# A change to a kernel

A Trainium2 kernel in Tile for eight cores. Each change is traced through the code before it is run; then its result is given, and at the end why.

## The inputs

From the reference program:

~~~python
D_MODEL = 1024
BATCH = 1
SEQ = 512
DEPTH = 1
HEAD_DIM = 64
NSA_HEADS = 8
NSA_KV_HEADS = 2
NSA_GROUP = NSA_HEADS // NSA_KV_HEADS
SB_HEADS = 8
CMP_LEN = 32
CMP_STRIDE = 16
CMP_HIDDEN = 256
SEL_LEN = 64
SEL_TOPK = 4
WINDOW = 512
Q_BLOCK = 128
N_BUCKETS = 32
MAX_DISTANCE = 128
D_FF = 4 * D_MODEL
EPS = 1e-6
NEG = -1e30
FORCE_BONUS = 1e4
NSA_Q_W = NSA_HEADS * HEAD_DIM
NSA_KV_W = NSA_KV_HEADS * HEAD_DIM
SB_W = SB_HEADS * HEAD_DIM
SPLITS = (NSA_Q_W, 6 * NSA_KV_W, 3 * NSA_HEADS, 3 * SB_W, 2 * D_MODEL)
IN_COLS = sum(SPLITS)
kernel_name = 'hybrid_nsa_stickbreaking_block'
_drawn_inputs = setup_float32
def setup_float32(seed: int = 0) -> dict:
    key = jax.random.key(0)
    ks = jax.random.split(key, 20)
    def nrm(k, shape, scale):
        return jax.random.normal(k, shape, jnp.float32) * scale
    flat_in = CMP_LEN * HEAD_DIM
    return {
        'x': nrm(ks[0], (BATCH, SEQ, D_MODEL), 1.0),
        'norm_attn': 1.0 + nrm(ks[1], (DEPTH, D_MODEL), 0.1),
        'w_in': nrm(ks[2], (DEPTH, D_MODEL, IN_COLS), D_MODEL ** -0.5),
        'rel_bias': nrm(ks[3], (N_BUCKETS, NSA_HEADS), 0.5),
        'cmp_k_pe': nrm(ks[4], (DEPTH, CMP_LEN, HEAD_DIM), 0.1),
        'cmp_k_w1': nrm(ks[5], (DEPTH, flat_in, CMP_HIDDEN), flat_in ** -0.5),
        'cmp_k_b1': nrm(ks[6], (DEPTH, CMP_HIDDEN), 0.02),
        'cmp_k_w2': nrm(ks[7], (DEPTH, CMP_HIDDEN, HEAD_DIM), CMP_HIDDEN ** -0.5),
        'cmp_v_pe': nrm(ks[8], (DEPTH, CMP_LEN, HEAD_DIM), 0.1),
        'cmp_v_w1': nrm(ks[9], (DEPTH, flat_in, CMP_HIDDEN), flat_in ** -0.5),
        'cmp_v_b1': nrm(ks[10], (DEPTH, CMP_HIDDEN), 0.02),
        'cmp_v_w2': nrm(ks[11], (DEPTH, CMP_HIDDEN, HEAD_DIM), CMP_HIDDEN ** -0.5),
        'w_up_nsa': nrm(ks[12], (DEPTH, NSA_Q_W, D_MODEL), NSA_Q_W ** -0.5),
        'w_up_sb': nrm(ks[13], (DEPTH, SB_W, D_MODEL), SB_W ** -0.5),
        'w_out': nrm(ks[14], (DEPTH, D_MODEL, D_MODEL), D_MODEL ** -0.5),
        'norm_mlp': 1.0 + nrm(ks[15], (DEPTH, D_MODEL), 0.1),
        'w_ff1': nrm(ks[16], (DEPTH, D_MODEL, D_FF), D_MODEL ** -0.5),
        'w_ff2': nrm(ks[17], (DEPTH, D_FF, D_MODEL), D_FF ** -0.5),
        'norm_final': 1.0 + nrm(ks[18], (D_MODEL,), 0.1),
    }
def setup_float32(seed=0):
    import zlib
    import numpy as np
    out = dict(_drawn_inputs(seed))
    spreads = {}
    factors = {'cmp_k_pe': 24.838, 'cmp_k_b1': 64.0, 'cmp_v_pe': 3.828, 'cmp_v_b1': 8.0}
    for name, (base, spread) in spreads.items():
        noise = np.random.default_rng([zlib.crc32(name.encode()), seed]).standard_normal(out[name].shape)
        drawn = base * np.exp(spread * noise) if base else spread * noise
        out[name] = __import__('jax').numpy.asarray(drawn.astype(out[name].dtype))
    for name, factor in factors.items():
        out[name] = (out[name] * factor).astype(out[name].dtype)
    return out
def setup_inputs():
    return {k: jnp.asarray(v).astype(jnp.bfloat16) for k, v in setup_float32(0).items()}
~~~

## The kernel

This version passes the check below. Parts that the changes do not touch are left out, as marked.

~~~python
import math
import numpy as np
import ml_dtypes
import concourse.bass as bass
from concourse import mybir
BF = mybir.dt.bfloat16
F32 = mybir.dt.float32
ALU = mybir.AluOpType
ACTF = mybir.ActivationFunctionType
AX = mybir.AxisListType
NEG = -1e30
GROUPS = [list(range(8))]
# ... lines 13 to 22 left out
def _constants():
    p = np.arange(128)[:, None]
    f = np.arange(128)[None, :]
    ident = (p == f).astype(np.float32)
# ... lines 27 to 39 left out
    own = (p % 16 == f[:, 0:16] % 16).astype(np.float32)
# ... lines 41 to 67 left out
        self.tc, self.engine = tc, engine
# ... lines 69 to 73 left out
def kernel(tc, ins, outs):
# ... lines 75 to 86 left out
    V = InOrder(tc, nc.vector)
    S = InOrder(tc, nc.scalar)
    T = InOrder(tc, nc.tensor)
    G = nc.gpsimd
    with tc.sbuf_pool(name="sb", bufs=1) as sb, tc.psum_pool(name="ps", bufs=8) as ps, \
            tc.tile_pool(name="dr", bufs=1, space=bass.MemoryType.DRAM) as dr:
        def bank(name="bank"):
            return ps.tile([128, 512], F32, name=name, tag="bank")
        imp_mine = sb.tile([128, 32], F32, name="imp_mine")
        imp_all = sb.tile([128, 8, 32], F32, name="imp_all")
        gm_mine = [sb.tile([128, 8, 64], BF, name="gm_mine%d" % j) for j in range(2)]
        gm_all = [sb.tile([128, 8, 64], BF, name="gm_all%d" % j) for j in range(2)]
        rq_mine = sb.tile([16, 4], F32, name="rq_mine")
        rq_all = sb.tile([128, 4], F32, name="rq_all")
        o_mine = sb.tile([128, 8, 64], BF, name="o_mine")
        o_all = sb.tile([128, 8, 64], BF, name="o_all")
        o_sb = sb.tile([128, 8, 64], BF, name="o_sb")
        ob_all = sb.tile([128, 8, 64], BF, name="ob_all")
        h2_mine = [[sb.tile([128, 4, 32], BF, name="h2_mine%d%d" % (c, h)) for h in range(2)] for c in range(2)]
        h2_all = [[sb.tile([128, 8, 4, 32], BF, name="h2_all%d%d" % (c, h)) for h in range(2)] for c in range(2)]
        y_mine = [sb.tile([128, 1024], BF, name="y_mine%d" % u) for u in range(4)]
        y_all = [sb.tile([128, 1024], BF, name="y_all%d" % u) for u in range(4)]
        out_mine = [sb.tile([64, 256], BF, name="out_mine%d" % u) for u in range(4)]
        out_all = [sb.tile([64, 8, 256], BF, name="out_all%d" % u) for u in range(4)]
        idn = sb.tile([128, 128], BF, name="idn")
        cb = sb.tile([128, 512], BF, name="cb")
        cend = sb.tile([128, 332], BF, name="cend")
        x_sb = [sb.tile([128, 1024], BF, name="x_sb%d" % t_) for t_ in range(4)]
# ... lines 115 to 129 left out
        mhalf = sb.tile([128, 1], F32, name="mhalf")
        zt = sb.tile([128, 512], BF, name="zt")
# ... lines 132 to 135 left out
        w_qv = sb.tile([128, 8, 128], BF, name="w_qv")
# ... lines 137 to 139 left out
        w_g = sb.tile([128, 8, 256], BF, name="w_g")
        Q = InOrder(tc, nc.sync)
        Q.dma_start(out=x_sb[0][:], in_=x_d[0:128, :])
        S.dma_start(out=x_sb[1][:], in_=x_d[128:256, :])
        Q.dma_start(out=idn[:], in_=id_d[:, :])
        Q.dma_start(out=x_sb[2][:], in_=x_d[256:384, :])
        Q.dma_start(out=x_sb[3][:], in_=x_d[384:512, :])
        Q.dma_start(out=oh[:], in_=oh_d[:, :])
        G.dma_start(out=rel[0:32, :], in_=ins["rel_bias"][:, bass.ds(pid, 1)])
        small = nc.allow_non_contiguous_dma(reason="small vectors")
        with small:
            Q.dma_start(out=g_at[:], in_=ins["norm_attn"][0].rearrange("(k p) -> p k", p=128))
        Q.dma_start(out=pe[:, 0:64], in_=ins["cmp_k_pe"][0])
        Q.dma_start(out=pe[:, 64:128], in_=ins["cmp_v_pe"][0])
        Q.dma_start(out=w_kc[:], in_=w_d[:, :, bass.ds(grp * 64 + 512, 64)])
        Q.dma_start(out=w_qv[:, :, 0:64], in_=w_d[:, :, bass.ds(pid * 64, 64)])
        Q.dma_start(out=w_qv[:, :, 64:128], in_=w_d[:, :, bass.ds(grp * 64 + 640, 64)])
        Q.dma_start(out=w1[0][:], in_=ins["cmp_k_w1"][0].rearrange("(i d) n -> d i n", d=128))
        Q.dma_start(out=w2[:, 0, :, :], in_=ins["cmp_k_w2"][0].rearrange("(h p) d -> p h d", p=128))
        Q.dma_start(out=w_k[:, :, 0:64], in_=w_d[:, :, bass.ds(grp * 64 + 1024, 64)])
        Q.dma_start(out=w_k[:, :, 64:128], in_=w_d[:, :, bass.ds(grp * 64 + 768, 64)])
        def load_middle():
            with nc.allow_non_contiguous_dma(reason="small vectors"):
                Q.dma_start(out=b1[:, 0, :], in_=ins["cmp_k_b1"][0].rearrange("(h p) -> p h", p=128))
# ... lines 164 to 175 left out
        def load_v(q, ev=None):
            if ev is not None:
                G.tensor_copy(w1[1][0:1, q * 8, 0:1], ev)
            Q.dma_start(out=w1[1][:, q * 8:q * 8 + 8, :],
                        in_=ins["cmp_v_w1"][0, q * 1024:q * 1024 + 1024].rearrange("(i d) n -> d i n", d=128))
            if q == 0:
                return
            with nc.allow_non_contiguous_dma(reason="small vectors"):
# ... lines 184 to 206 stand in the diff
                Q.dma_start(out=w_o[q - 4][:], in_=wo[(q - 4) // 2, (q - 4) % 2])
            elif q < 10:
                if ev is not None:
                    G.tensor_copy(w_f1[h][0:1, 0, 0:1], ev)
                for hh in range(2):
                    Q.dma_start(out=w_f1[h][:, 2 * hh:2 * hh + 2, :], in_=f1[h][:, hh])
            else:
                if ev is not None:
                    G.tensor_copy(w_f2[h][0:1, 0, 0:1], ev)
                Q.dma_start(out=w_f2[h][:], in_=f2[:, h * 2:h * 2 + 2, :])
        def load_consts():
            Q.dma_start(out=cend[:], in_=ce_d[:, :])
            with nc.allow_non_contiguous_dma(reason="small vectors"):
                Q.dma_start(out=g_mlp[:], in_=ins["norm_mlp"][0].rearrange("(k p) -> p k", p=128))
        def load_tail():
            for c in range(2):
                for hf in range(2):
                    lo = c * 64 + hf * 32
                    Q.dma_start(out=x_own[lo:lo + 32, :],
                                in_=x_d[bass.ds(pid * 64 + c * 32, 32), hf * 512:hf * 512 + 512])
        def load_final():
            Q.dma_start(out=g_fin[:],
                        in_=ins["norm_final"].rearrange("(q n) -> q n", q=4).unsqueeze(0).to_broadcast([16, 4, 256]))
        ident = idn[:]
        negtri = cb[:, 0:128]
        negones = cb[:, 128:256]
        msb = cb[:, 256:384]
        flip = cb[:, 384:512]
        own, unit, pairu = cf[:, 0:16], cf[:, 16:20], cf[:, 20:84]
        tie, okm, bonus = cf[:, 84:148], cf[:, 148:180], cf[:, 180:212]
# ... lines 237 to 248 stand in the diff
            junk = sb.tile([128, 1024], BF, name="junk")
            junk2 = sb.tile([128, 1024], BF, name="junk2")
            diag = sb.tile([128, 4, 128], BF, name="diag")
            g_atf = sb.tile([128, 8], F32, name="g_atf")
            hT2 = [sb.tile([128, 2, 512], BF, name="hT%d" % q) for q in range(4)]
            hT = [hT2[k // 2][:, k % 2, :] for k in range(8)]
            def warm(rhs, n=1):
                w_ = bank("warm")
                c_ = min(512, rhs.shape[-1])
                for _ in range(n):
                    T.matmul(w_[:, 0:c_], zt[:, 0:128], rhs[:, 0:c_], start=True, stop=True)
            warm(zt[:], 7)
            def sumsq(ti):
                if ti % 2 == 0:
                    S.activation(junk[:], x_sb[ti][:], ACTF.Square, accum_out=ss[:, ti:ti + 1])
                else:
                    V.scalar_tensor_tensor(junk2[:], x_sb[ti][:], 1.0, x_sb[ti][:], ALU.mult, ALU.mult,
                                           accum_out=ss[:, ti:ti + 1])
            def power(u):
                p_ = slice(2 * u, 2 * u + 2)
                V.tensor_scalar(rs[:, p_], ss[:, p_], 1.0 / 1024, 1e-6, ALU.mult, ALU.add)
# ... lines 270 to 276 stand in the diff
            sumsq(3)
            def diagonal(ti):
                if ti < 2:
                    S.activation(diag[:, ti, :], ident, ACTF.Copy, scale=rs[:, ti:ti + 1])
                    return
                V.tensor_scalar(diag[:, ti, :], ident, rs[:, ti:ti + 1], None, ALU.mult)
            def transposes(ti):
                c_ = (ti % 2) * 128
                for k in range(8):
                    T.matmul(hT_ps[ti // 2][k // 2][:, (k % 2) * 256 + c_:(k % 2) * 256 + c_ + 128],
                             x_sb[ti][:, k * 128:(k + 1) * 128], diag[:, ti, :], start=True, stop=True)
            def evict(u):
                h_ = slice(u * 256, u * 256 + 256)
                for q in range(4):
                    src = hT_ps[u][q][:].rearrange("p (k t) -> p k t", k=2)
                    if q % 2 == 1:
                        for k in range(2):
                            S.activation(hT2[q][:, k, h_], src[:, k, :], ACTF.Copy, scale=g_atf[:, 2 * q + k:2 * q + k + 1])
                    else:
                        V.tensor_tensor(hT2[q][:, :, h_], src,
                                        g_atf[:, 2 * q:2 * q + 2].unsqueeze(2).to_broadcast([128, 2, 256]), ALU.mult)
            tab_sb = sb.tile([128, 8], BF, name="tab_sb")
# ... lines 299 to 304 stand in the diff
            load_middle()
            BT = sb.tile([128, 256], BF, name="BT")
            BR = sb.tile([128, 256], BF, name="BR")
            BcT = sb.tile([31, 512], BF, name="BcT")
            th = tab_d[:].tensor
            base = tab_d[:].offset
# ... lines 311 to 319 stand in the diff
            V.tensor_copy(g_atf[:], g_at[:])
            diagonal(2)
            diagonal(3)
            def proj(w, lo, n):
                b = bank()
                for k in range(8):
                    T.matmul(b[0:n, :], w[:, k, lo:lo + n], hT[k], start=(k == 0), stop=(k == 7))
# ... lines 327 to 332 left out
            ka = [[bank("ka%d%d" % (u, a)) for a in range(2)] for u in range(2)]
            for v in range(2):
                G.memset(kx[v][64:128, 511:512], 0.0)
            def kvc(u):
                h_ = slice(u * 256, u * 256 + 256)
                for k in range(8):
                    for a in range(2):
                        T.matmul(ka[u][a][64 * a:64 * a + 64, 0:256], w_kc[:, k, :], hT[k][:, h_],
                                 start=(k == 0), stop=(k == 7), tile_position=(0, 64 * a))
            kvc(0)
            pep = bank()
            for v in range(2):
                for a in range(2):
                    T.matmul(pep[64 * a:64 * a + 64, 64 * v:64 * v + 32], pe[:, 64 * v:64 * v + 64], ident[0:32, a:32 + a],
                             start=True, stop=True, tile_position=(0, 64 * a), skip_group_check=True)
# ... lines 348 to 362 stand in the diff
                for h in range(2):
                    for i in range(16):
                        T.matmul(hv[:, h, :], w1[v][:, i, h * 128:h * 128 + 128], kx[v][:, 2 * i:2 * i + 16 * 32 + 1:16],
                                 start=(i == 0), stop=(i == 15))
                return hv
            def hidden_act(v, hv):
                bt = sb.tile([128, 2, 1], F32, name="bt%d" % v)
                V.tensor_tensor(bt[:], hv[:, :, 32:33], b1[:, v, :].unsqueeze(2), ALU.add)
                hx = sb.tile([128, 2, 31], F32, name="hx%d" % v)
                V.tensor_tensor(hx[:], hv[:, :, 0:31], bt[:].to_broadcast([128, 2, 31]), ALU.add)
                h3 = sb.tile([128, 2, 31], F32, name="h3%d" % v)
                V.tensor_tensor(h3[:], hx[:], hx[:], ALU.mult)
                V.tensor_scalar(h3[:], h3[:], 0.044715, 1.0, ALU.mult, ALU.add)
                V.tensor_tensor(h3[:], h3[:], hx[:], ALU.mult)
                S.activation(h3[:], h3[:], ACTF.Tanh, scale=math.sqrt(2.0 / math.pi))
                hid = sb.tile([128, 2, 31], BF, name="hid%d" % v)
# ... lines 379 to 385 stand in the diff
            part(kb, w_k, 0, 4)
            kc = sb.tile([64, 31], BF, name="kc")
            vc = sb.tile([31, 64], BF, name="vc")
            cs = bank("cs")
            csv = cs[:].rearrange("p (a c) -> p a c", a=4)
            for ti in range(4):
                T.matmul(csv[:, ti, 0:31], BcT[:, ti * 128:(ti + 1) * 128], flip[0:31, 97:128], start=(ti == 0), stop=False,
                         skip_group_check=True)
            b = bank()
            for h in range(2):
                T.matmul(b[0:64, 0:31], w2[:, 0, h, :], hid_k[:, h, :], start=(h == 0), stop=(h == 1))
            V.tensor_scalar(kc[:], b[0:64, 0:31], 0.5, None, ALU.mult)
            S.activation(kx[1][0:64, 0:512], qb[64:128, :], ACTF.Copy)
            part(kb, w_k, 4, 6)
            VA = sb.tile([128, 4, 3, 65], BF, name="VA")
            G.memset(VA[:, :, :, 64:65], 1.0)
            gt = sb.tile([128, 4, 3], F32, name="gt")
            vb = {}
            def values_mm(ti):
                b = vb[ti] = bank()
                for k in range(8):
                    T.matmul(b[:, 0:195], hT[k][:, ti * 128:(ti + 1) * 128], w_v[:, k, :], start=(k == 0), stop=(k == 7))
            def values_act(ti):
                b = vb[ti]
                src = b[:, 0:192].rearrange("p (v d) -> p v d", v=3)
                if ti < 2:
                    S.activation(VA[:, ti, :, 0:64], src, ACTF.Copy)
                    S.activation(gt[:, ti, :], b[:, 192:195], ACTF.Copy)
                else:
                    V.tensor_copy(VA[:, ti, :, 0:64], src)
                    V.tensor_copy(gt[:, ti, :], b[:, 192:195])
            V.tensor_copy(QS[0:64, :], QW[0:64, :])
            V.tensor_copy(kx[1][64:128, 0:511], qb[64:128, 1:512])
            for ti in range(4):
                T.matmul(csv[:, ti, 0:31], QW[0:64, ti * 128:(ti + 1) * 128], kc[:], start=False, stop=True,
                         skip_group_check=True)
            part(kb, w_k, 6, 8)
            BRp = bank()
            T.matmul(BRp[:, 0:128], BT[:, 128:256], flip, start=True, stop=True)
            T.matmul(BRp[:, 128:256], BT[:, 0:128], flip, start=True, stop=True)
            sbb = bank("sbb")
            part(sbb, w_sb, 0, 4)
# ... lines 428 to 431 left out
            V.tensor_tensor(ce[:, :, 0:31], csv[:, :, 0:31], cm[:].unsqueeze(2).to_broadcast([128, 4, 31]), ALU.subtract)
            S.activation(ce[:, :, 0:31], ce[:, :, 0:31], ACTF.Exp)
            S.activation(KS[0:64, :], kb[64:128, :], ACTF.Copy)
            S.activation(BR[:], BRp[:, 0:256], ACTF.Copy)
            S.activation(KW[0:64, :], kb[0:64, :], ACTF.Copy)
# ... lines 437 to 440 left out
            V.tensor_reduce(cz[:], ce[:, :, 0:31], AX.X, ALU.add)
            V.tensor_reduce(imu[:], ce4, AX.X, ALU.add)
            V.reciprocal(cz[:], cz[:])
            V.tensor_tensor(imu[:, :, 1:8], imu[:, :, 1:8], ce4[:, :, 0:7, 3], ALU.add)
            V.memset(cz[0:31, 0:1], 0.0)
            V.tensor_tensor(im, imu[:], cz[:].unsqueeze(2).to_broadcast([128, 4, 8]), ALU.mult)
            inc_imp = cc.remote_dma_broadcast_einops(imp_all[:], imp_mine[:], remote_sem=s_imp, repeat="R p c -> S p R c")
            load_v(1, imp_mine[0:1, 0:1])
            load_g()
# ... lines 450 to 459 stand in the diff
                out = []
                for ti in range(4):
                    n = (ti + 1) * 128
                    b = bank()
                    T.matmul(b[:, 0:n], Q[0:64, ti * 128:n], K[0:64, 0:n], start=True, stop=True, skip_group_check=True)
                    out.append((b, n))
                for b, n in out:
                    m = min(256, n)
                    T.matmul(b[:, n - m:n], ident, BR[:, 256 - m:256], start=False, stop=True, skip_group_check=True)
# ... lines 469 to 473 left out
            part(sbb, w_sb, 4, 8)
# ... lines 475 to 477 left out
            S.activation(gth[0:1, 0:1], mhalf[0:1, :], ACTF.Softplus)
            qsb = sb.tile([64, 512], BF, name="qsb")
            ksb = sb.tile([64, 512], BF, name="ksb")
            S.activation(qsb[:], sbb[0:64, :], ACTF.Copy, scale=0.125)
            S.activation(ksb[:], sbb[64:128, :], ACTF.Copy)
            zb = [bank("z%d" % j) for j in range(4)]
            sp = [sb.tile([128, 512 - 128 * j], BF, name="sp%d" % j) for j in range(4)]
            for j in range(4):
                T.matmul(zb[j][:, 0:512 - 128 * j], ksb[:, j * 128:(j + 1) * 128], qsb[:, j * 128:512], start=True, stop=True,
                         skip_group_check=True)
            for j in range(4):
                T.matmul(zb[j][:, 0:128], ident, msb, start=False, stop=True, skip_group_check=True)
                S.activation(sp[j][:], zb[j][:, 0:512 - 128 * j], ACTF.Softplus)
            values_mm(0)
            values_mm(1)
            aa = []
            for j in range(4):
                n = 512 - 128 * j
                T.matmul(zb[j][:, 0:n], negtri, sp[j][:], start=False, stop=True, skip_group_check=True)
                for jj in range(j + 1, 4):
                    T.matmul(zb[j][:, (jj - j) * 128:n], negones, sp[jj][:], start=False, stop=True,
                             skip_group_check=True)
                a_ = sb.tile([128, n], BF, name="aa%d" % j)
                S.activation(a_[:], zb[j][:, 0:n], ACTF.Exp)
                aa.append(a_)
            mwb = bank("mwb")
            for ti in range(4):
                T.matmul(mwb[64:65, ti * 128:(ti + 1) * 128], mw[:, ti:ti + 1], ident, start=True, stop=True)
            cc.wait_inc(s_imp, inc_imp, acquire=[imp_all[:]])
# ... lines 507 to 512 left out
            V.tensor_tensor(sc[:], sc[:], bonus, ALU.add)
            sc4 = sc[:].rearrange("p (a n) -> p a n", a=4)
            df = sb.tile([128, 4, 8, 8], F32, name="df")
            V.tensor_tensor(df[:], sc4.unsqueeze(2).to_broadcast([128, 4, 8, 8]),
                            sc4.unsqueeze(3).to_broadcast([128, 4, 8, 8]), ALU.subtract)
            V.tensor_tensor(df[:], df[:],
                            tie.rearrange("p (n m) -> p n m", n=8).unsqueeze(1).to_broadcast([128, 4, 8, 8]), ALU.is_gt)
            rk = sb.tile([128, 4, 8], F32, name="rk")
            V.tensor_reduce(rk[:], df[:], AX.X, ALU.add)
            mx = sb.tile([128, 4, 33], BF, name="mx")
            G.memset(mx[:, :, 32:33], 0.0)
            V.tensor_scalar(mx[:, :, 0:8], rk[:], 3.5, NEG, ALU.is_gt, ALU.mult)
            G.memset(mx[:, :, 8:32], 0.0)
            V.tensor_tensor(bm[:], bm[:], mx[:, :, 0:8], ALU.add)
# ... lines 527 to 529 left out
            b = bank()
            for ti in range(4):
                T.matmul(b[64:97, ti * 128:(ti + 1) * 128], mx[:, ti, :], ident, start=True, stop=True)
            V.tensor_copy(QS[64:97, :], b[64:97, :])
            load_late(4, QS[64:65, 0:1])
            load_late(5)
            load_late(6)
            values_act(0)
            values_act(1)
            def tpass(Q, K, kk, name):
                out = []
                for j in range(4):
                    n = 512 - 128 * j
                    m = min(256, n)
                    b = bank()
                    T.matmul(b[:, 0:n], K[0:kk, j * 128:(j + 1) * 128], Q[0:kk, j * 128:512], start=True, stop=True,
                             skip_group_check=True)
                    T.matmul(b[:, 0:m], flip, BT[:, 0:m], start=False, stop=True, skip_group_check=True)
                    p_ = sb.tile([128, n], BF, name="%s%d" % (name, j))
                    S.activation(p_[:], b[:, 0:n], ACTF.Exp)
                    out.append(p_)
                return out
            def pv(P, Vt, name):
                o = bank(name)
                ov = o[:].rearrange("p (a c) -> p a c", a=4)
                for ti in range(4):
                    for j in range(ti + 1):
                        T.matmul(ov[:, ti, 0:65], P[j][:, (ti - j) * 128:(ti - j + 1) * 128], Vt[:, j, :],
                                 start=(j == 0), stop=(j == ti))
                return ov
            PW = tpass(QW, KW, 65, "pw")
            PS = tpass(QS, KS, 97, "psl")
# ... lines 562 to 572 stand in the diff
            pT = sb.tile([31, 512], BF, name="pT")
            S.activation(pT[:], b[0:31, :], ACTF.Copy)
            vcb = bank()
            for h in range(2):
                T.matmul(vcb[0:31, 0:64], hid_v[:, h, :], w2[:, 1, h, :], start=(h == 0), stop=(h == 1))
            V.tensor_scalar(vc[:], vcb[0:31, 0:64], 0.5, None, ALU.mult)
            ow = pv(PW, VA[:, :, 1, :], "ow")
# ... lines 580 to 598 stand in the diff
            onb = [sb.tile([128, 64], BF, name="onb%d" % ti) for ti in range(4)]
            V.reciprocal(rz[:, :, 1:2], ow[:, :, 64:65])
            V.tensor_tensor(cg[:, :, 2:3], cg[:, :, 2:3], rz[:, :, 1:2], ALU.mult)
            V.tensor_tensor(on[:], ow[:, :, 0:64], cg[:, :, 2:3].to_broadcast([128, 4, 64]), ALU.mult)
            V.reciprocal(rz[:, :, 0:1], os_[:, :, 64:65])
            V.tensor_tensor(cg[:, :, 1:2], cg[:, :, 1:2], rz[:, :, 0:1], ALU.mult)
# ... lines 605 to 636 stand in the diff
            for j in range(2):
                cc.wait_inc(s_gm[j], inc_gm[j], acquire=[gm_all[j][:]])
                V.tensor_tensor(m1[j][:], gm_all[j][:, 4:8, :], u1[j][:, 0:256].rearrange("p (m t) -> p m t", m=4), ALU.mult)
                V.tensor_tensor(m0[j][:], gm_all[j][:, 0:4, :], u0[j][:, 0:256].rearrange("p (m t) -> p m t", m=4), ALU.mult)
                V.tensor_tensor(mixT[j][:], m0[j][:], m1[j][:], ALU.add)
            x2h = sb.tile([128, 512], BF, name="x2h")
            x2l = sb.tile([128, 512], BF, name="x2l")
            sq = sb.tile([128, 2], F32, name="sq")
            squ = sb.tile([128, 4], F32, name="squ")
            xp = [bank("xp%d" % a) for a in range(2)]
            tb = [bank("h2t%d" % a) for a in range(2)]
            inc_h2 = [[0, 0], [0, 0]]
            g4 = g_mlp[:].rearrange("p (h a q) -> p a h q", h=2, a=2)
# ... lines 650 to 658 stand in the diff
                                lo = 64 * c + 32 * hf
# ... lines 660 to 678 stand in the diff
                ca = slice(a * 256, a * 256 + 256)
                V.tensor_tensor(x2l[:, ca], xp[a][:, 0:256], x2h[:, ca], ALU.subtract)
                S.activation(junk[:, ca], xp[a][:, 0:256], ACTF.Square, accum_out=sq[:, a:a + 1])
            load_late(10, h2_mine[1][1][0:1, 0, 0:1])
# ... lines 683 to 701 stand in the diff
                fb = [bank("fb%d" % mm) for mm in range(2)]
                for h in range(2):
                    cc.wait_inc(s_h2[2 * c + h], inc_h2[c][h], acquire=[h2_all[c][h][:]])
                    for mm in range(2):
                        for m in (2 * mm, 2 * mm + 1):
                            for k in range(4 * h, 4 * h + 4):
                                T.matmul(fb[mm][:, (m % 2) * 256:(m % 2) * 256 + 256], w_f1[h][:, k % 4, m * 128:(m + 1) * 128],
                                         h2_all[c][h][:, :, k % 4, :], start=(k == 0 and m % 2 == 0), stop=(k == 7 and m % 2 == 1), skip_group_check=True)
                for mm in range(2):
                    b = fb[mm]
                    S.activation(rl[mm][:], b[:], ACTF.Relu)
                    for m in (2 * mm, 2 * mm + 1):
                        o_ = (m % 2) * 256
# ... lines 715 to 722 stand in the diff
            cc.wait_inc(s_rq, inc_rq, acquire=[rq_all[:]])
            def ff2(u, lo, hi, evict):
                b = bank()
                for m in range(4):
                    T.matmul(b[:, 0:hi - lo], act[u // 2][:, m, u % 2].rearrange("p r i -> p (r i)"),
                             w_f2[m // 2][:, m % 2, lo:hi], start=(m == 0), stop=(m == 3))
                if evict is S:
# ... lines 730 to 756 stand in the diff
                send(u)
            ff2(2, 0, 512, S)
            reduce(0)
# ... lines 760 to 778 stand in the diff
~~~

## The check

Each version is built for the chip and then run in the instruction-level simulator with its race detector on. The run must end, and the outputs must be finite and agree with the reference within bounds. A version can fail by a data race, a semaphore race, a deadlock, NaN or inf, wrong values, a read of memory that it has not written, or a refusal by the build. The simulator fills memory that was never written with NaN and refuses most reads of bytes that still belong to an earlier tile. Tile gives a tile its slot at its first write; tiles of one tag take their slots in the order in which the code first writes them, while other ready work may be reordered; a deadlock over slots is found when the kernel is built.

## Change 1, to the kernel above

~~~diff
--- before.py
+++ after.py
@@ -184,23 +184,23 @@
                 Q.dma_start(out=b1[:, 1, :], in_=ins["cmp_v_b1"][0].rearrange("(h p) -> p h", p=128))
             Q.dma_start(out=w2[:, 1, :, :], in_=ins["cmp_v_w2"][0].rearrange("(h p) d -> p h d", p=128))
         G.memset(KW[64:65, :], 1.0)
-        w_up = [sb.tile([128, 4, 1024], BF, name="w_up%d" % q) for q in range(2)]
+        w_u = [[sb.tile([128, 2, 1024], BF, name="w_u%d%d" % (n_, a)) for a in range(2)] for n_ in range(2)]
         w_o = [sb.tile([128, 2, 1024], BF, name="w_o%d" % q) for q in range(4)]
         w_f1 = [sb.tile([128, 4, 512], BF, name="w_f1%d" % q) for q in range(2)]
         w_f2 = [sb.tile([128, 2, 1024], BF, name="w_f2%d" % q) for q in range(2)]
         def load_g():
             Q.dma_start(out=w_g[:], in_=w_d[:, :, bass.ds(pid * 256 + 2840, 256)])
         def load_late(q, ev=None):
-            un = ins["w_up_nsa"][0].rearrange("(r d) n -> d r n", d=64)
-            us = ins["w_up_sb"][0].rearrange("(r d) n -> d r n", d=64)
+            un = ins["w_up_nsa"][0].rearrange("(k p) n -> p k n", p=128)
+            us = ins["w_up_sb"][0].rearrange("(k p) n -> p k n", p=128)
             wo = ins["w_out"][0].rearrange("(a r j p) n -> j a p r n", a=2, r=2, j=2)
             f1 = ins["w_ff1"][0].rearrange("(h a q p) n -> a p h q n", h=2, a=2, q=2)
             f2 = ins["w_ff2"][0].rearrange("(k p) n -> p k n", p=128)
             h = q % 2
             if q < 2:
-                Q.dma_start(out=w_up[h][64:128, :, :], in_=us[:, h * 4:h * 4 + 4, :])
+                Q.dma_start(out=w_u[1][h][:], in_=us[:, h * 2:h * 2 + 2, :])
             elif q < 4:
-                Q.dma_start(out=w_up[h][0:64, :, :], in_=un[:, h * 4:h * 4 + 4, :])
+                Q.dma_start(out=w_u[0][h][:], in_=un[:, h * 2:h * 2 + 2, :])
             elif q < 8:
                 if ev is not None:
                     G.tensor_copy(w_o[q - 4][0:1, 0, 0:1], ev)
@@ -237,12 +237,13 @@
         coll = tc.collective(
             replica_groups=GROUPS,
             shared_outs=[t_[:] for t_ in [imp_all, rq_all] + gm_all + h2_all[0] + h2_all[1] + y_all + out_all]
-            + [o_all[0:64], ob_all[64:128]],
-            sems=18,
+            + [o_all[:], ob_all[:]],
+            sems=20,
         )
         with coll as cc:
             s_imp, s_o, s_ob, s_rq = cc.sems[0:4]
             s_gm = cc.sems[16:18]
+            s_yb, s_outb = cc.sems[18:20]
             s_h2, s_y, s_out = cc.sems[4:8], cc.sems[8:12], cc.sems[12:16]
             ss = sb.tile([128, 4], F32, name="ss")
             rs = sb.tile([128, 4], F32, name="rs")
@@ -270,7 +271,7 @@
                 G.tensor_tensor(rs[:, p_], rs[:, p_], mhalf[:].to_broadcast([128, 2]), ALU.pow)
             sumsq(0)
             sumsq(1)
-            warm(x_sb[0][:], 3)
+            warm(x_sb[0][:], 2)
             warm(x_sb[1][:], 2)
             power(0)
             sumsq(2)
@@ -299,6 +300,9 @@
             tp = bank()
             for q in range(8):
                 T.matmul(tp[:, q:q + 1], oh[:, q::8], rel[:, :], start=True, stop=True)
+            hT_ps = [[bank("hTp%d%d" % (u, q)) for q in range(4)] for u in range(2)]
+            diagonal(0)
+            diagonal(1)
             S.activation(tab_sb[:], tp[:, 0:8], ACTF.Copy)
             tab_d = dr.tile([1, 1024], BF, name="tab_d")
             Q.dma_start(out=tab_d[:].rearrange("o (p q) -> (o p) q", q=8), in_=tab_sb[:])
@@ -311,9 +315,6 @@
             Q.dma_start(out=BT[:], in_=bass.AP(th, base + 511 - 127, [[1, 128], [1, 256]]))
             Q.dma_start(out=BcT[:], in_=bass.AP(th, base, [[16, 31], [1, 512]]))
             load_rest()
-            hT_ps = [[bank("hTp%d%d" % (u, q)) for q in range(4)] for u in range(2)]
-            diagonal(0)
-            diagonal(1)
             transposes(0)
             transposes(1)
             power(1)
@@ -348,15 +349,20 @@
             for v in range(2):
                 V.tensor_copy(kx[v][:, 512:544], pep[:, 64 * v:64 * v + 32])
             V.tensor_copy(kx[0][64:128, 0:255], ka[0][1][64:128, 1:256])
+            qb = bank("qb")
+            def qv(u):
+                h_ = slice(u * 256, u * 256 + 256)
+                for k in range(8):
+                    T.matmul(qb[:, h_], w_qv[:, k, :], hT[k][:, h_], start=(k == 0), stop=(k == 7), skip_group_check=True)
+            qv(0)
             kvc(1)
             S.activation(kx[0][0:64, 0:256], ka[0][0][0:64, 0:256], ACTF.Copy)
             S.activation(kx[0][0:64, 256:512], ka[1][0][0:64, 0:256], ACTF.Copy)
             V.tensor_copy(kx[0][64:128, 255:511], ka[1][1][64:128, 0:256])
-            qb = bank("qb")
+            qv(1)
             def part(b, w, k0, k1, lo=0, n=128):
                 for k in range(k0, k1):
                     T.matmul(b[0:n, :], w[:, k, lo:lo + n], hT[k], start=(k == 0), stop=(k == 7))
-            part(qb, w_qv, 0, 4)
             def hidden_mm(v):
                 hp = bank("hidp%d" % v)
                 hv = hp[:, 0:66].rearrange("p (h c) -> p h c", h=2)
@@ -379,7 +385,6 @@
                 V.scalar_tensor_tensor(hid[:], h3[:], 1.0, hx[:], ALU.add, ALU.mult)
                 return hid
             hv_k = hidden_mm(0)
-            part(qb, w_qv, 4, 8)
             hid_k = hidden_act(0, hv_k)
             S.activation(QW[0:64, :], qb[0:64, :], ACTF.Copy, scale=0.125)
             kb = bank("kb")
@@ -450,10 +455,10 @@
             for q in range(4):
                 load_late(q)
             load_tail()
-            gth = sb.tile([128, 512], F32, name="gth")
+            load_consts()
+            gth = sb.tile([1, 4], F32, name="gth")
             def gate(m, b):
-                S.activation(gth[:], b[:], ACTF.Tanh, scale=0.5)
-                S.activation(gm_mine[m][:], gth[:].rearrange("p (s t) -> p s t", s=8), ACTF.Copy, scale=0.5, bias=0.5)
+                S.activation(gm_mine[m][:], b[:].rearrange("p (s t) -> p s t", s=8), ACTF.Sigmoid)
                 return cc.remote_dma_broadcast_einops(gm_all[m][:], gm_mine[m][:], remote_sem=s_gm[m],
                                                       rearrange="R p S t -> S p R t")
             def rowpass(Q, K):
@@ -562,11 +567,13 @@
             cpb = sb.tile([128, 4, 31], BF, name="cpb")
             V.tensor_tensor(cpb[:], ce[:, :, 0:31], cz[:].unsqueeze(2).to_broadcast([128, 4, 31]), ALU.mult)
             hid_v = hidden_act(1, hv_v)
+            S.activation(gth[0:1, 1:2], mhalf[0:1, :], ACTF.Sigmoid)
             values_mm(2)
             values_mm(3)
             values_act(2)
             values_act(3)
-            S.activation(gt[:], gt[:], ACTF.Tanh, scale=0.5)
+            cg = sb.tile([128, 4, 3], F32, name="cg")
+            S.activation(cg[:], gt[:], ACTF.Sigmoid)
             b = bank()
             for ti in range(4):
                 T.matmul(b[0:31, ti * 128:(ti + 1) * 128], cpb[:, ti, :], ident, start=True, stop=True)
@@ -580,19 +587,18 @@
             os_ = pv(PS, VA[:, :, 2, :], "os")
             ob = bank("osb")
             for j in range(4):
-                T.matmul(ob[64:128, j * 128:512], VA[:, j, 0, 0:64], aa[j][:], start=(j == 0), stop=True,
-                         skip_group_check=True)
-            S.activation(o_sb[64:128, :, :].rearrange("p s t -> p (s t)"), ob[64:128, :], ACTF.Copy)
-            inc_ob = cc.remote_dma_broadcast_einops(ob_all[64:128], o_sb[64:128], remote_sem=s_ob, rearrange="R p S t -> S p R t")
-            load_late(7, o_sb[64:65, 0, 0:1])
+                for a in range(2):
+                    T.matmul(ob[64 * a:64 * a + 64, j * 128:512], VA[:, j, 0, 0:64], aa[j][:], start=(j == 0), stop=True,
+                             tile_position=(0, 64 * a), skip_group_check=True)
+            S.activation(o_sb[:].rearrange("p s t -> p (s t)"), ob[:], ACTF.Copy)
+            inc_ob = cc.remote_dma_broadcast_einops(ob_all[:], o_sb[:], remote_sem=s_ob, rearrange="R p S t -> S p R t")
+            load_late(7, o_sb[0:1, 0, 0:1])
             oc = bank("oc")
             ocv = oc[:].rearrange("p (a c) -> p a c", a=4)
             for ti in range(4):
                 T.matmul(ocv[:, ti, 0:64], pT[:, ti * 128:(ti + 1) * 128], vc[:], start=True, stop=True)
             gb = bank("gb0")
             part(gb, w_g, 0, 4)
-            cg = sb.tile([128, 4, 3], F32, name="cg")
-            V.tensor_scalar(cg[:], gt[:], 1.0, 0.5, ALU.add, ALU.mult)
             rz = sb.tile([128, 4, 2], F32, name="rz")
             on = sb.tile([128, 4, 64], F32, name="on")
             on2 = sb.tile([128, 4, 64], F32, name="on2")
@@ -605,32 +611,36 @@
             V.tensor_tensor(on2[:], ocv[:, :, 0:64], cg[:, :, 0:1].to_broadcast([128, 4, 64]), ALU.mult)
             V.tensor_tensor(on[:], on[:], on2[:], ALU.add)
             part(gb, w_g, 4, 8)
-            inc_gm = [gate(0, gb)]
             for ti in range(4):
                 V.scalar_tensor_tensor(onb[ti][:], os_[:, ti, 0:64], cg[:, ti, 1:2], on[:, ti, :], ALU.mult, ALU.add)
             ot = [bank("ot%d" % u) for u in range(2)]
             for ti in range(4):
-                T.matmul(ot[ti // 2][0:64, (ti % 2) * 128:(ti % 2) * 128 + 128], onb[ti][:], ident, start=True, stop=True)
-            gb = bank("gb1")
-            part(gb, w_g, 0, 8, 128)
-            om = o_mine[0:64, :, :].rearrange("p s t -> p (s t)")
-            S.activation(om[:, 0:256], ot[0][0:64, 0:256], ACTF.Copy)
-            V.tensor_copy(om[:, 256:512], ot[1][0:64, 0:256])
-            inc_o = cc.remote_dma_broadcast_einops(o_all[0:64], o_mine[0:64], remote_sem=s_o, rearrange="R p S t -> S p R t")
-            load_consts()
-            inc_gm.append(gate(1, gb))
+                for a in range(2):
+                    T.matmul(ot[ti // 2][64 * a:64 * a + 64, (ti % 2) * 128:(ti % 2) * 128 + 128], onb[ti][:], ident,
+                             start=True, stop=True, tile_position=(0, 64 * a), skip_group_check=True)
+            gb1 = bank("gb1")
+            part(gb1, w_g, 0, 8, 128)
+            om = o_mine[:].rearrange("p s t -> p (s t)")
+            S.activation(om[:, 0:256], ot[0][:, 0:256], ACTF.Copy)
+            V.tensor_copy(om[:, 256:512], ot[1][:, 0:256])
+            inc_o = cc.remote_dma_broadcast_einops(o_all[:], o_mine[:], remote_sem=s_o, rearrange="R p S t -> S p R t")
+            inc_gm = [gate(0, gb), gate(1, gb1)]
             load_late(8, gm_mine[1][0:1, 0, 0:1])
             load_late(9)
             u1 = [bank("u1%d" % j) for j in range(2)]
             u0 = [bank("u0%d" % j) for j in range(2)]
-            for ub, p0, src, s_, inc in ((u1, 64, ob_all, s_ob, inc_ob), (u0, 0, o_all, s_o, inc_o)):
-                cc.wait_inc(s_, inc, acquire=[src[p0:p0 + 64]])
-                for j in range(2):
+            for ub, w_, src, s_, inc in ((u1, w_u[1], ob_all, s_ob, inc_ob), (u0, w_u[0], o_all, s_o, inc_o)):
+                cc.wait_inc(s_, inc, acquire=[src[:]])
+                for sw in range(2):
+                    warm(zt[:, 0:64])
                     for r2 in range(4):
-                        m = 2 * r2 + j
-                        for r in range(8):
-                            T.matmul(ub[j][:, r2 * 64:r2 * 64 + 64], w_up[r // 4][p0:p0 + 64, r % 4, m * 128:(m + 1) * 128],
-                                     src[p0:p0 + 64, r, :], start=(r == 0), stop=(r == 7))
+                        for a in range(4):
+                            for j in range(2):
+                                p0 = 64 * (j ^ sw)
+                                m = 2 * r2 + j
+                                T.matmul(ub[j][:, r2 * 64:r2 * 64 + 64], w_[a // 2][p0:p0 + 64, a % 2, m * 128:(m + 1) * 128],
+                                         src[p0:p0 + 64, 2 * a + (j ^ sw), :], start=(sw == 0 and r2 == 0 and a == 0),
+                                         stop=(sw == 1 and a == 3), skip_group_check=True)
             m1 = [sb.tile([128, 4, 64], F32, name="m1%d" % q) for q in range(2)]
             m0 = [sb.tile([128, 4, 64], F32, name="m0%d" % q) for q in range(2)]
             mixT = [sb.tile([128, 4, 64], BF, name="mixT%d" % q) for q in range(2)]
@@ -650,9 +660,21 @@
             for a in range(2):
                 ca = slice(a * 256, a * 256 + 256)
                 T.matmul(xp[a][:, 0:256], ident, x_own[:, ca], start=True, stop=True, skip_group_check=True)
+            def flush(a):
+                for q in range(2):
+                    T.matmul(tb[a][:, q * 128:(q + 1) * 128], x2h[:, (2 * a + q) * 128:(2 * a + q + 1) * 128], ident,
+                             start=True, stop=True)
+                tbv = tb[a][:, 0:256].rearrange("p (q c h t) -> p c h q t", q=2, c=2, h=2)
+                for c in range(2):
+                    V.tensor_tensor(h2_mine[c][a][:].rearrange("p (h q) t -> p h q t", h=2), tbv[:, c],
+                                    g4[:, a].unsqueeze(3).to_broadcast([128, 2, 2, 32]), ALU.mult)
+                    inc_h2[c][a] = cc.remote_dma_broadcast_einops(h2_all[c][a][:], h2_mine[c][a][:],
+                                                                  remote_sem=s_h2[2 * c + a], repeat="R p k t -> S p R k t")
             for a in range(2):
                 ca = slice(a * 256, a * 256 + 256)
                 for j in range(2):
+                    if a == 1 and j == 1:
+                        flush(0)
                     for r2 in range(4):
                         for c in range(2):
                             for hf in range(2):
@@ -660,19 +682,7 @@
                                 T.matmul(xp[a][lo:lo + 32, 0:256], mixT[j][:, r2, c * 32:c * 32 + 32],
                                          w_o[2 * j + r2 // 2][:, r2 % 2, hf * 512 + a * 256:hf * 512 + a * 256 + 256],
                                          start=False, stop=True, tile_position=(0, lo), skip_group_check=True)
-                if a == 1:
-                    flush(0)
                 S.activation(x2h[:, ca], xp[a][:, 0:256], ACTF.Copy)
-                def flush(a):
-                    for q in range(2):
-                        T.matmul(tb[a][:, q * 128:(q + 1) * 128], x2h[:, (2 * a + q) * 128:(2 * a + q + 1) * 128], ident,
-                                 start=True, stop=True)
-                    tbv = tb[a][:, 0:256].rearrange("p (q c h t) -> p c h q t", q=2, c=2, h=2)
-                    for c in range(2):
-                        V.tensor_tensor(h2_mine[c][a][:].rearrange("p (h q) t -> p h q t", h=2), tbv[:, c],
-                                        g4[:, a].unsqueeze(3).to_broadcast([128, 2, 2, 32]), ALU.mult)
-                        inc_h2[c][a] = cc.remote_dma_broadcast_einops(h2_all[c][a][:], h2_mine[c][a][:],
-                                                                      remote_sem=s_h2[2 * c + a], repeat="R p k t -> S p R k t")
             warm(zt[:], 1)
             flush(1)
             for a in range(2):
@@ -683,19 +693,14 @@
             load_late(11)
             load_final()
             yb = [bank("yb%d" % u) for u in range(4)]
-            for q2 in range(2):
-                for src in (x2h, x2l):
-                    for u in range(4):
-                        T.matmul(yb[u][0:64, 0:256], cend[:, 68 + 66 * u + 1 - q2:68 + 66 * u + 65 - q2],
-                                 src[:, q2 * 256:q2 * 256 + 256], start=(src is x2h and q2 == 0), stop=True,
-                                 skip_group_check=True)
+            def prefill(u, src):
+                for q2 in range(2):
+                    T.matmul(yb[u][0:64, 0:256], cend[:, 68 + 66 * u + 1 - q2:68 + 66 * u + 65 - q2],
+                             src[:, q2 * 256:q2 * 256 + 256], start=(src is x2h and q2 == 0), stop=True, skip_group_check=True)
+            for u in range(4):
+                prefill(u, x2h)
             V.tensor_tensor(sq[:, 0:1], sq[:, 0:1], sq[:, 1:2], ALU.add)
             V.tensor_scalar(squ[:], unit, sq[:, 0:1], None, ALU.mult)
-            rqb = bank()
-            T.matmul(rqb[0:16, 0:4], own, squ[:], start=True, stop=True)
-            V.tensor_scalar(rq_mine[:], rqb[0:16, 0:4], 1.0 / 1024, 1e-6, ALU.mult, ALU.add)
-            V.reciprocal(rq_mine[:], rq_mine[:])
-            inc_rq = cc.remote_dma_broadcast_einops(rq_all[:], rq_mine[:], remote_sem=s_rq, repeat="R i u -> S (R i) u")
             rl = [sb.tile([128, 512], F32, name="rl%d" % q) for q in range(2)]
             act = [sb.tile([128, 4, 2, 8, 16], BF, name="act%d" % c) for c in range(2)]
             for c in range(2):
@@ -715,8 +720,14 @@
                         V.tensor_tensor(act[c][:, m].rearrange("p a r i -> p r a i"),
                                         rl[mm][:, o_:o_ + 256].rearrange("p (r a i) -> p r a i", r=8, a=2),
                                         b[:, o_:o_ + 256].rearrange("p (r a i) -> p r a i", r=8, a=2), ALU.mult)
+            rqb = bank()
+            T.matmul(rqb[0:16, 0:4], own, squ[:], start=True, stop=True)
+            V.tensor_scalar(rq_mine[:], rqb[0:16, 0:4], 1.0 / 1024, 1e-6, ALU.mult, ALU.add)
+            V.reciprocal(rq_mine[:], rq_mine[:])
+            inc_rq = cc.remote_dma_broadcast_einops(rq_all[:], rq_mine[:], remote_sem=s_rq, repeat="R i u -> S (R i) u")
             gf32 = sb.tile([64, 256], F32, name="gf32")
             V.tensor_scalar(gf32[:], g_fin[:], 32.0, None, ALU.mult)
+            sem = {}
             sq3 = sb.tile([64, 4], F32, name="sq3")
             rr3 = sb.tile([64, 4], F32, name="rr3")
             inc_y, inc_out = {}, {}
@@ -730,27 +741,34 @@
                     S.activation(y_mine[u][:, lo:hi], b[:, 0:hi - lo], ACTF.Copy, scale=rq_all[:, u:u + 1])
                 else:
                     V.tensor_scalar(y_mine[u][:, lo:hi], b[:, 0:hi - lo], rq_all[:, u:u + 1], None, ALU.mult)
-            def send(u):
-                inc_y[u] = cc.remote_dma_broadcast_einops(y_all[u][:], y_mine[u][:], remote_sem=s_y[u],
-                                                          rearrange="R (S i) n -> S (R i) n")
-            def reduce(u):
-                cc.wait_inc(s_y[u], inc_y[u], acquire=[y_all[u][:]])
-                for q in range(4):
-                    T.matmul(yb[u][0:64, 0:256], cend[:, 3 - q:67 - q], y_all[u][:, q * 256:q * 256 + 256],
-                             start=False, stop=True, skip_group_check=True)
+            def send(u, lo=0, hi=1024):
+                key = (u, lo)
+                sem[key] = s_y[u] if lo == 0 else s_yb
+                inc_y[key] = cc.remote_dma_broadcast_einops(y_all[u][:, lo:hi], y_mine[u][:, lo:hi], remote_sem=sem[key],
+                                                            rearrange="R (S i) n -> S (R i) n")
+            def reduce(u, pieces=((0, 1024),)):
+                prefill(u, x2l)
+                for lo, hi in pieces:
+                    cc.wait_inc(sem[u, lo], inc_y[u, lo], acquire=[y_all[u][:, lo:hi]])
+                    for q in range(lo // 256, hi // 256):
+                        T.matmul(yb[u][0:64, 0:256], cend[:, 3 - q:67 - q], y_all[u][:, q * 256:q * 256 + 256],
+                                 start=False, stop=True, skip_group_check=True)
                 S.activation(junk[0:64, 0:256], yb[u][0:64, 0:256], ACTF.Square, accum_out=sq3[:, u:u + 1])
-            def norm(u):
+            def norm(u, parts=((0, 64),)):
                 pb = bank()
                 T.matmul(pb[0:64, 0:1], pairu[0:64, :], sq3[:, u:u + 1], start=True, stop=True)
                 V.tensor_scalar(rr3[:, u:u + 1], pb[0:64, 0:1], 1.0, 1024e-6, ALU.mult, ALU.add)
                 G.tensor_tensor(rr3[:, u:u + 1], rr3[:, u:u + 1], mhalf[0:64, :], ALU.pow)
                 V.scalar_tensor_tensor(out_mine[u][:], yb[u][0:64, 0:256], rr3[:, u:u + 1], gf32[:], ALU.mult, ALU.mult)
-                inc_out[u] = cc.remote_dma_broadcast_einops(out_all[u][:], out_mine[u][:], remote_sem=s_out[u],
-                                                            repeat="R p n -> S p R n")
+                for lo, hi in parts:
+                    sem["o", u, lo] = s_out[u] if lo == 0 else s_outb
+                    inc_out[u, lo] = cc.remote_dma_broadcast_einops(out_all[u][lo:hi], out_mine[u][lo:hi],
+                                                                    remote_sem=sem["o", u, lo], repeat="R p n -> S p R n")
             ov = outs[0][0].rearrange("(r u i) (q n) -> u (i q) r n", u=4, i=16, q=4)
-            def store(u):
-                cc.wait_inc(s_out[u], inc_out[u], acquire=[out_all[u][:]])
-                nc.sync.dma_start(out=ov[u], in_=out_all[u][:])
+            def store(u, parts=((0, 64),)):
+                for lo, hi in parts:
+                    cc.wait_inc(sem["o", u, lo], inc_out[u, lo], acquire=[out_all[u][lo:hi]])
+                    nc.sync.dma_start(out=ov[u][lo:hi], in_=out_all[u][lo:hi])
             for u in range(2):
                 ff2(u, 0, 512, S)
                 ff2(u, 512, 1024, V)
@@ -760,19 +778,19 @@
             ff2(2, 512, 1024, V)
             send(2)
             norm(0)
-            ff2(3, 0, 512, S)
+            halves = ((0, 512), (512, 1024))
+            for lo, hi in halves:
+                ff2(3, lo, lo + 256, S)
+                ff2(3, lo + 256, hi, V)
+                send(3, lo, hi)
             reduce(1)
-            ff2(3, 512, 768, S)
-            ff2(3, 768, 1024, V)
-            send(3)
             norm(1)
-            warm(w_o[3][:, 1, :], 2)
             store(0)
             reduce(2)
             norm(2)
             store(1)
-            warm(w_o[2][:, 1, :], 2)
-            reduce(3)
-            norm(3)
+            reduce(3, halves)
+            ends = ((0, 32), (32, 64))
+            norm(3, ends)
             store(2)
-            store(3)
+            store(3, ends)
~~~

### Trace

1. The hunks in order.
 - `w_up` (two tiles) becomes `w_u` (four), with sources as `(k p) n`.
 - `shared_outs` takes full `o_all`, `ob_all`; sems go from 18 to 20, adding `s_yb`, `s_outb`.
 - One warm matmul fewer; `hT_ps` names and `diagonal(0/1)` move above the `tab_sb` copy.
 - `qb` is filled by column halves (`qv`).
 - `load_consts` moves earlier; `gth` shrinks to [1,4]; gates use Sigmoid; `cg` moves up.
 - `ob`, `ot`, `o_sb`, `o_mine` are filled on 128 partitions by column tiles; both gates follow the `o` send.
 - The up-projection is re-looped over `sw`, `r2`, `a`, `j`.
 - `flush` moves; `prefill` is split; the `rq` block follows the FF1 loop.
 - `send`, `reduce`, `norm`, `store` gain pieces; the tail is reordered.

2. Weights. Old size is 2 x 8192 B per partition, new 4 x 4096 B: equal. Row = k*128+p, so head r = 2k + p//64 sits at partitions 64*(r%2), k = r//2. The loads cover k = 0,1 (`h`=0) and 2,3 (`h`=1) for both `w_u[1]` and `w_u[0]`, all 128 partitions. No printed reader of `w_up` remains.

3. Early reorder. `diagonal(0)` reads `rs[:, 0:1]`, written by `power(0)` above it. Moving `bank("hTp..")` calls allocates nothing, since slots come at first write, in `transposes`. The `tab_sb` copy now waits behind two scalar activations whose inputs need nothing from `tab_sb`. No cycle.

4. `qb`. Does `qv(1)` with `start=(k == 0)` destroy the first half? The Trainium skill's PSUM page says that `first_mm` clears the bits over the whole bank, not the data. Columns 0:256 had all eight k by then, and `qv(1)` adds only to 256:512, so the finished half stays. `qv(0)` reads `hT[k][:, 0:256]`, the same bytes as `kvc(0)`, ahead of it. First-write order is now ka00, ka01, pep, qb, ka10, ka11: six banks, with `pep` read by vector copies that wait on nothing later. `QW` and `kx[1]` read `qb` after `qv(1)`.

5. Gates. `cg` = Sigmoid(gt) equals the old 0.5*(tanh(0.5g)+1); it is written after `values_act(2)`, `values_act(3)` and before its first vector use. `gth[0:1, 0:1]` and `[0:1, 1:2]` fit [1,4]. `gm_mine` gets 8x64 from 512 columns directly. Input is PSUM and output bf16 SBUF on ScalarE, legal.

6. Stick-breaking output. For j=0, `ob[0:64, 0:512]` then `ob[64:128, 0:512]`, each with start. Does the second start spoil the first? They touch quadrants 0-1 and 2-3, which are separate zero regions. j=3 adds on 384:512 in both. The scalar copy reads all 128 partitions, all written. Column tiles of one row group in one bank are allowed.

7. `ot`. ti=0 writes columns 0:128 in both halves, ti=1 columns 128:256 with a new start; nothing accumulates, so cleared bits do not matter. `om[:, 0:256]` by ScalarE and `om[:, 256:512]` by VectorE read different banks and cover all of `o_mine` before its broadcast.

8. Slots there: ow, os, osb, oc, gb0, ot0, ot1, gb1 are eight. Does holding gb0 longer block gb1? osb frees on a scalar copy before, ow/os/oc free on vector operations that precede the `ot` matmuls; none needs gb1. The next tile, a warm, finds freed banks. No cycle.

9. Up-projection. For sw=0, a=0: j=0 uses p0=0, head 0; j=1 uses p0=64, head 1. For sw=1: j=0 uses p0=64, head 1; j=1 head 0. At a=3, sw=1: heads 7 and 6. Every j therefore gets heads 0..7. Start happens once per bank (sw=0, r2=0, a=0); columns for r2=1..3 find clear bits and overwrite, then add. sw=1 adds on set bits. Correct sums.

10. Row tiles. u1[0] is written by row tile 0 in sw=0 and row tile 64 in sw=1, and the PSUM page warns of collisions between row tiles in one bank. Is there overlap? Within a sweep each bank has one row tile. Between sweeps `warm(zt[:, 0:64])` runs a K=128 matmul using all row groups, into another live bank; `T` is in order, so the second sweep cannot run beside the first. From u1 to u0 the banks differ. The question closes on that warm line.

11. `flush(0)` at a=1, j=1 reads `x2h[:, 0:256]`, written by the activation ending a=0. It writes `tb[0]`, another bank, so `xp[1]` keeps its bits. `inc_h2` for a=0 and a=1 are both set before the FF1 waits. `load_late(10, h2_mine[1][1])` follows `flush(1)`.

12. `yb`. `prefill(u, x2h)` starts the bank with q2=0 and adds q2=1; `prefill(u, x2l)` inside `reduce` adds with start False, before the y pieces. `x2l` was written earlier. Each yb keeps its own bank: four yb plus two fb of c=0 plus two of c=1 are eight; fb are released by relu and the product, so rqb and ff2 banks follow. `cend` is loaded earlier than before.

13. `rq`. `squ` is written before the loop, `rqb` after it, then the send, then `wait_inc(s_rq)`. Every core sends before it waits, and the `h2` waits do not need rq.

14. Split sends. u=3: lo=0 uses `s_y[3]`, lo=512 uses `s_yb`, the latter once only. The two `ff2` calls of each half write lo:lo+256 and lo+256:hi, so each half is complete at its send. `reduce(3, halves)` reads q=0,1 after the first wait and q=2,3 after the second. `norm(3, ends)` uses `s_out[3]` for 0:32 and `s_outb` for 32:64; keys ("o",3,0) and ("o",3,32) match in `store`. `ov[3][lo:hi]` has 32 rows, 8, 256, matching `out_all[3][lo:hi]`. Sems 18 and 19 lie within 20.

15. Cross-core order in the tail: sends of u=3 precede `reduce(1)`; `reduce(2)` waits on `send(2)`, issued earlier; stores follow norms. Every wait has its send earlier in the same program on all cores. The pieces are slices of `y_all` and `out_all` registered whole; how the builder handles such slices is not shown, and the slices are plain.

16. Weighing: no fault is found. The riskiest new access is the second sweep into u1/u0 from the other row tile, closed by `warm(zt[:, 0:64])` at each sweep's start. The expected result is a pass.

Verdict before the run: it passes the check (chance of passing: 80 in 100).

### Result

The version failed with a data race.

~~~text
concourse.bass_interp.WorkerRaceCondition: Worker process crashed during simulation: 3 (exit code 1), 5 (exit code 1), 6 (exit code 1), 8 (exit code 1)
Worker 3 raised bass_rust.PsumBankConflict: PSUM bank conflict (core 2): PE WRITE(u10_874) and the earlier PE WRITE(u10_874) both use PSUM bank 6, partitions 0-31, and nothing orders them: the earlier instruction is PE instruction #758 and engine PE is only synchronized with PE instructions through #646. PSUM collision: two Tensor Engine matmuls from different row tiles (stationary operands at SBUF partitions 0 and 64, tiling mode 64x128) write the same PSUM bank quadrant (partitions 0-127 and 0-127) without ordering. The PE array runs different row tiles of one tiling mode concurrently; on tr [cut]
Prior Instruction I-911 :  PE Matmult out=[dt.float32@u10_874_set+192:[[512, 128], [1, 64]]] in=[dt.bfloat16@ob_all_120_set+384:[[512, 64], [1, 64]], dt.bfloat16@w_u11_200_set+1792:[[2048, 64], [1, 128]]] start_tensor_calc=False stop_tensor_calc=False tile_size=(64, 128) tile_position=(0, 0) ldweights=False  layer=timed_kernel
Current Instruction I-915 :  PE Matmult out=[dt.float32@u10_874_set:[[512, 128], [1, 64]]] in=[dt.bfloat16@ob_all_120_set+32832:[[512, 64], [1, 64]], dt.bfloat16@w_u10_199_set+131072:[[2048, 64], [1, 128]]] start_tensor_calc=False stop_tensor_calc=False tile_size=(64, 128) tile_position=(64, 0) ldweights=False  layer=timed_kernel
Prior Instruction Traceback:
File "kernel.py", line 641, in kernel
T.matmul(ub[j][:, r2 * 64:r2 * 64 + 64], w_[a // 2][p0:p0 + 64, a % 2, m * 128:(m + 1) * 128],
File "kernel.py", line 72, in call
return self.tc.keep_in_program_order(op(*args, **kwargs))
~~~

## Trying a fix

I-911 writes `u10+192` from `w_u11+1792`: the `u1` pass, sw=0, r2=3, a=3, j=0, row tile 0. I-915 writes `u10` at column 0 from partitions 64: sw=1, r2=0, a=0, j=0. Both fill `u1[0]`, because the change's `p0 = 64 * (j ^ sw)` swaps row tiles while the output stays `ub[j]`. `warm` gives no order that the detector counts: PE is synchronized only through #646, the earlier write is #758. The explanation is cut after "on tr". `u1[1]` and both `u0` banks share the slip. Here each row tile can get its own bank. Output `ub[j ^ sw]` keeps even heads in bank 0, odd heads in bank 1, with j choosing 256 of 512 columns, so four banks still suffice. VectorE must then gate and add both halves. A semaphore between sweeps would serialize them instead.

~~~diff
--- before.py
+++ after.py
@@ -639,14 +639,20 @@
                                 p0 = 64 * (j ^ sw)
                                 m = 2 * r2 + j
-                                T.matmul(ub[j][:, r2 * 64:r2 * 64 + 64], w_[a // 2][p0:p0 + 64, a % 2, m * 128:(m + 1) * 128],
+                                T.matmul(ub[j ^ sw][:, j * 256 + r2 * 64:j * 256 + r2 * 64 + 64],
+                                         w_[a // 2][p0:p0 + 64, a % 2, m * 128:(m + 1) * 128],
                                          src[p0:p0 + 64, 2 * a + (j ^ sw), :], start=(sw == 0 and r2 == 0 and a == 0),
-                                         stop=(sw == 1 and a == 3), skip_group_check=True)
+                                         stop=(a == 3), skip_group_check=True)
             m1 = [sb.tile([128, 4, 64], F32, name="m1%d" % q) for q in range(2)]
+            m_odd = sb.tile([128, 4, 64], F32, name="m_odd")
             m0 = [sb.tile([128, 4, 64], F32, name="m0%d" % q) for q in range(2)]
             mixT = [sb.tile([128, 4, 64], BF, name="mixT%d" % q) for q in range(2)]
             for j in range(2):
                 cc.wait_inc(s_gm[j], inc_gm[j], acquire=[gm_all[j][:]])
-                V.tensor_tensor(m1[j][:], gm_all[j][:, 4:8, :], u1[j][:, 0:256].rearrange("p (m t) -> p m t", m=4), ALU.mult)
-                V.tensor_tensor(m0[j][:], gm_all[j][:, 0:4, :], u0[j][:, 0:256].rearrange("p (m t) -> p m t", m=4), ALU.mult)
+                for mt, ub, m_lo in ((m1[j], u1, 4), (m0[j], u0, 0)):
+                    V.tensor_tensor(mt[:], gm_all[j][:, m_lo:m_lo + 4, :],
+                                    ub[0][:, j * 256:j * 256 + 256].rearrange("p (m t) -> p m t", m=4), ALU.mult)
+                    V.tensor_tensor(m_odd[:], gm_all[j][:, m_lo:m_lo + 4, :],
+                                    ub[1][:, j * 256:j * 256 + 256].rearrange("p (m t) -> p m t", m=4), ALU.mult)
+                    V.tensor_tensor(mt[:], mt[:], m_odd[:], ALU.add)
                 V.tensor_tensor(mixT[j][:], m0[j][:], m1[j][:], ALU.add)
             x2h = sb.tile([128, 512], BF, name="x2h")
~~~

Each bank now has one row tile. Its single start clears all 512 columns' bits, so every region's a=0 overwrites and a=1 to 3 add. Four `u` banks remain; with two `xp` and two `tb` they make eight. `m_odd` adds 1024 B per partition, less than the shrunken `gth` freed. Each vector operation reads one PSUM tensor. The remaining risk is a later fault hidden by the first, chiefly in the split sends, so a pass is likely but unsure. Chance of passing: 80 in 100.

The patched version passed the check.

The run confirms that one row tile per bank satisfies the detector and keeps the sums within bounds; the patched version was not run on a chip. The patch cures the fault without added order on TensorE. It costs four more VectorE operations per `j` and `m_odd`. "Each vector operation reads one PSUM tensor" is false: the added `V.tensor_tensor(mt[:], mt[:], m_odd[:], ALU.add)` reads none. The `stop` hunk was not tested alone.

## Why change 1 failed

The Trainium skill's PSUM page gives the rule: TensorE writes from different row tiles of one tiling mode into one bank and quadrant raise error 1004 on trn2, and software must synchronize them. Tile adds nothing there beyond queue order.

The passing kernel kept one row tile per bank: `p0` was 64 for all of `u1` and 0 for all of `u0`.

Whether these particular lines, with the full-array matmul of 64 columns between the sweeps, would do harm on a chip is unclear.

The trace in hindsight. Step 10 went wrong. It met the hazard, then closed it with "`T` is in order, so the second sweep cannot run beside the first" and "closes on that warm line". It took issue order, plus a matmul into another bank, for synchronization. `warm` is one more TensorE matmul in queue order, so it creates no semaphore-carrying dependency between the sweeps.

The PSUM page of the Trainium skill, which step 10 itself invoked, also says that matmuls start and complete in program order. That does not exempt row tiles, since the page lists their collision as measured.

Step 10's pair of `u1` against `u0` was rightly dismissed: different banks. The arithmetic of step 9 holds, and the patched version keeps its pairing of heads with partitions, but that arithmetic says nothing about the race. Step 16 named this access as the riskiest, yet repeated the false closure.

To carry over. When a change makes different row tiles of one tiling mode (here those at partitions 0 and 64) write one PSUM bank and quadrant, give each row tile its own bank, or look for a semaphore-carrying dependency between them, such as another engine's read of that bank; a filler matmul in queue order is not accepted as one.
